# A change to a kernel

A Trainium2 kernel in Tile. Each change is traced through the code before it is run; then its result is given, and at the end why.

## The inputs

From the reference program:

~~~python
D_MODEL = 1024
BATCH = 1
SEQ = 256
DEPTH = 2
N_MIXERS = 2
N_SUBLAYERS = 3
ATTN_HEADS = 8
ATTN_HEAD_DIM = D_MODEL // (2 * ATTN_HEADS)
ATTN_V_DIM = 2 * ATTN_HEAD_DIM
Q_BLOCK = 128
NUM_BUCKETS = 32
MAX_DISTANCE = 128
HGRN_EXPAND = 128
HGRN_HEADS = D_MODEL // HGRN_EXPAND
HGRN_FORGET_DIM = HGRN_HEADS * HGRN_EXPAND
HGRN_HEAD_V = D_MODEL // HGRN_HEADS
HGRN_CHUNK = 64
D_FF = 2816
N_ATTN_LAYERS = (DEPTH + 1) // 2
N_HGRN_LAYERS = DEPTH // 2
EPS = 1e-6
N_ATTN_LAYERS_2 = (DEPTH + 1) // 2
N_CONV_LAYERS = DEPTH // 2
RMS_EPS = 1e-6
HEAD_DIM = 64
N_Q_HEADS = D_MODEL // HEAD_DIM
N_KV_HEADS = 4
GROUP = N_Q_HEADS // N_KV_HEADS
WINDOW = 128
ROT_DIM = HEAD_DIM // 4
ROPE_THETA = 500000.0
QKV_DIM = (N_Q_HEADS + 2 * N_KV_HEADS) * HEAD_DIM
NEG_INF = -1e30
CONV_WIDTH = 3
PEER_HEADS = 8
N_KEYS = 128
N_EXPERTS = N_KEYS * N_KEYS
PEER_TOPK = 16
QUERY_DIM = 256
QUERY_HALF = QUERY_DIM // 2
TOKEN_BLOCK = 128
_drawn_inputs = setup_inputs
def setup_inputs(seed=0):
    out = dict(first_inputs(seed))
    for name, value in second_inputs(seed + 1).items():
        if name != "x":
            out[name + "_2"] = value
    return out
def setup_inputs(seed=0):
    import zlib
    import numpy as np
    out = dict(_drawn_inputs(seed))
    spreads = {}
    factors = {'norm_g': 3.098,
     'attn_q_gain': 8.0,
     'attn_k_gain': 8.0,
     'attn_subln_gain': 5.699,
     'hgrn_out_gain': 8.0,
     'norm_ffn_2': 19.325,
     'attn_q_norm_2': 4.54,
     'attn_k_norm_2': 3.767,
     'attn_sinks_2': 34.984}
    for name, (base, spread) in spreads.items():
        noise = np.random.default_rng([zlib.crc32(name.encode()), seed]).standard_normal(out[name].shape)
        drawn = base * np.exp(spread * noise) if base else spread * noise
        out[name] = jnp.asarray(drawn.astype(out[name].dtype))
    for name, factor in factors.items():
        out[name] = (out[name] * factor).astype(out[name].dtype)
    return out
~~~

## The kernel

This version passes the check below. Parts that the changes do not touch are left out, as marked.

~~~python
import math
from contextlib import ExitStack
import numpy as np
import concourse.bass as bass
import concourse.tile as tile
from concourse import mybir
F32 = mybir.dt.float32
F32R = mybir.dt.float32r
F16 = mybir.dt.float16
U32 = mybir.dt.uint32
I32 = mybir.dt.int32
AF = mybir.ActivationFunctionType
# ... lines 13 to 15 left out
T = 256
D = 1024
KD = D // P
# ... lines 19 to 30 left out
WEIGHTS = {
# ... lines 32 to 37 left out
    "attn2": [("attn2_v", 2), ("attn2_kq", 10), ("attn2_o", 8)],
# ... lines 39 to 47 left out
                    ("lam", 256), ("rel", 8)]:
        PAR[name] = (o, o + n)
        o += n
# ... lines 51 to 58 stand in the diff
def _con_layout():
    o = 0
    for name, n in [("ident", 128), ("iota", 128), ("perm", 128), ("hot", 384), ("win", 256),
# ... lines 62 to 66 left out
def constants():
# ... lines 68 to 77 left out
    for m in range(384):
# ... lines 79 to 84 left out
        else:
            f = np.log(np.float32(d) / np.float32(16)) / np.float32(math.log(8.0)) * np.float32(16)
# ... lines 87 to 112 left out
class Forecast:
    HOP = 0.15
    LOAD = 2.0
    def __init__(self):
        self.clock = dict(pe=0.0, act=0.0, dve=0.0, dma=0.0)
        self.uses = {}
        self.slots = {}
    @staticmethod
    def place(ap):
# ... lines 122 to 124 left out
        hi = lo + sum(st * (n - 1) for st, n in dims[1:]) + 1
        return t, lo, hi
    def entries(self, ap):
        t, lo, hi = self.place(ap)
        name = t.name
        if name not in self.uses:
            meta = getattr(t, "tag_meta", None)
            before = 0.0
            if meta is not None:
                ring = self.slots.setdefault(t.tag, [])
                if len(ring) >= meta.bufs:
                    before = max([0.0] + [x for u in self.uses[ring[-meta.bufs]] for x in u[2:4]])
                ring.append(name)
            self.uses[name] = [[0, 1 << 30, before, before]]
        whole = str(getattr(t, "_space", "")).endswith(bass.MemoryType.PSUM)
# ... lines 140 to 145 stand in the diff
        for ap in ins:
            e = self.entries(ap)
            at = max([at] + [u[2] + self.HOP for u in e[3]])
            touched.append((e, 3))
        for ap in outs:
            e = self.entries(ap)
            at = max([at] + [max(u[2:4]) + (self.HOP if u[4:] != [engine] else 0.0) for u in e[3]])
            touched.append((e, 2))
        end = at + cost
        self.clock[engine] = end
        if engine == "dma":
            end += self.LOAD
        for (name, lo, hi, _), field in touched:
            for u in self.uses[name]:
                if u[0] == lo and u[1] == hi:
                    u[field] = max(u[field], end)
                    u[4:] = [engine]
                    break
            else:
                u = [lo, hi, 0.0, 0.0, engine]
                u[field] = end
                self.uses[name].append(u)
class Seen:
    def __init__(self, engine, name, forecast):
        self.engine, self.name, self.forecast = engine, name, forecast
    def __getattr__(self, op):
# ... lines 172 to 174 left out
        def call(*args, **kw):
# ... lines 176 to 181 left out
            if outs:
                self.forecast.add(self.name, self.cost(op, outs, ins), outs, ins)
# ... lines 184 to 200 left out
class Watched:
    def __init__(self, nc, forecast):
        self.nc = nc
        self.tensor = Seen(nc.tensor, "pe", forecast)
        self.scalar = Seen(nc.scalar, "act", forecast)
        self.vector = Seen(nc.vector, "dve", forecast)
        self.sync = Seen(nc.sync, "dma", forecast)
    def __getattr__(self, name):
        return getattr(self.nc, name)
class Kernel:
    def __init__(self, ctx, tc, a, out, stages):
        self.forecast = Forecast()
        self.ctx, self.tc, self.nc, self.a, self.out = ctx, tc, Watched(tc.nc, self.forecast), a, out
        self.waiting = []
        self.rings = {}
# ... lines 216 to 224 left out
    def go(self, chain):
        try:
            n = next(chain)
        except StopIteration:
            return
        if isinstance(n, tuple):
            self.waiting.append((n, chain))
# ... lines 232 to 238 stand in the diff
            for x in self.waiting:
                engine, *aps = x[0]
                now = clock["pe"]
                if engine != "pe":
                    if clock[engine] > now + BACKLOG:
                        continue
                    now = max(now, clock[engine])
                if self.due(engine, aps) <= now + 0.02:
                    self.waiting.remove(x)
# ... lines 248 to 251 left out
    def force(self):
        if self.waiting:
            x = min(self.waiting, key=lambda x: self.due(x[0][0], x[0][1:]))
            self.forecast.clock["pe"] = max(self.forecast.clock["pe"], self.due(x[0][0], x[0][1:]))
            self.waiting.remove(x)
            self.go(x[1])
        self.tick()
    def run_due(self):
        while True:
# ... lines 261 to 269 left out
    def drain(self):
        while self.pending or self.waiting:
            if self.waiting:
                self.force()
# ... lines 274 to 276 left out
    def make_plan(self):
# ... lines 278 to 292 left out
        for i, x in enumerate(w):
# ... lines 294 to 296 left out
            count[s] = count.get(s, 0) + 1
            if count[s] > 8:
                owed += ADA_RATE.get(s, 0.0)
            while owed >= 1.0 and ada:
# ... lines 301 to 311 left out
    def buffer(self, kind, n, dt):
        more = self.more.get(kind)
        if more is not None and self.owner[n] == self.stage:
# ... lines 315 to 319 left out
    def open_stage(self, stack, s):
        self.stage, self.more, self.turn = s, {}, {}
        for kind, n in zip(("raw", "whi", "wlo"), MORE.get(s, ())):
            self.more[kind] = (stack.enter_context(self.tc.tile_pool(name=f"{s}_{kind}", bufs=n)), n)
# ... lines 324 to 340 left out
    def loads(self):
        while self.n_dma < min(len(self.plan), self.n_proc + BASE["raw"]):
            self.dma_next()
        while self.n_dma < min(len(self.plan), self.n_proc + self.depth["raw"]):
# ... lines 345 to 347 left out
    def proc_next(self):
# ... lines 349 to 351 left out
        while self.n_dma <= self.n_proc:
# ... lines 353 to 365 left out
        else:
# ... lines 367 to 369 left out
            self.ada_done.add(i)
# ... lines 371 to 375 left out
    def take(self, name, i, held=0):
# ... lines 377 to 379 left out
        while self.n_w <= c + self.upcoming() - held and self.proc_next():
# ... lines 381 to 383 left out
        return h.rearrange("p (a b) -> p a b", b=P), l.rearrange("p (a b) -> p a b", b=P)
    def need_ada(self, cols):
        while not all(c in self.ada_done for c in cols):
# ... lines 387 to 393 stand in the diff
        ids = self.roles[role]
        i = ids[self.role_turn[role] % len(ids)]
        self.role_turn[role] += 1
        return self.tile(self.psum, [P, 512], F32, name=f"bank{i}")
    def tile(self, pool, shape, dtype, name, bufs=1):
        ring = self.rings.setdefault((id(pool), name), [])
# ... lines 400 to 406 stand in the diff
                self.go(x[1])
        tile = pool.tile(shape, dtype, name=name, bufs=bufs)
        ring.append(tile.tensor)
# ... lines 410 to 415 left out
    def par(self, name, i=None, n=1):
        o, e = PAR[name]
        return self.params[:, o:e] if i is None else self.params[:, o + i:o + i + n]
# ... lines 419 to 421 left out
    def rsqrt(self, ms):
        v = self.nc.vector
        n = ms.shape[-1]
        r = self.wk.tile([P, 3, 8], F32, name="rsq", bufs=3)
        x, y, b = r[:, 0, :n], r[:, 1, :n], r[:, 2, :n]
        v.tensor_scalar(x, ms, EPS, None, op0=OP.add)
        v.tensor_scalar(b.bitcast(I32), x.bitcast(I32), 1, None, op0=OP.logical_shift_right)
        v.tensor_scalar(y.bitcast(I32), b.bitcast(I32), -1.0, float(0x5f3759df), op0=OP.mult, op1=OP.add)
        v.tensor_scalar(x, x, -0.5, None, op0=OP.mult)
        for _ in range(3):
            v.tensor_mul(b, y, y)
# ... lines 433 to 447 stand in the diff
        return y
    def token_stats(self, ps, sq, w, n):
        for tt in range(2):
            self.nc.tensor.matmul(ps[:, tt * n:tt * n + n], sq[:, tt * P:tt * P + P], w, start=True, stop=True)
    def token_rows(self, ps, rs):
        for tt in range(2):
            self.nc.tensor.matmul(ps[:, tt * P:tt * P + P], rs[:, tt:tt + 1].to_broadcast([P, P]), self.ident,
                                  start=True, stop=True)
    def lead(self, s, ks=slice(0, KD)):
# ... lines 457 to 473 left out
        nc.vector.scalar_tensor_tensor(col(self.gain, 0), col(self.gain, 0), 1.0, col(self.params, g0),
                                       op0=OP.add, op1=OP.mult)
# ... lines 476 to 484 left out
    def squares(self, j):
# ... lines 486 to 489 left out
        else:
            sq = self.wk.tile([P, T], F32, name="sq", bufs=2)
            nc.scalar.activation(sq, self.xt[:, j], AF.Square)
            nc.vector.tensor_add(self.ss, self.ss, sq)
    def squares_pe(self, j):
        nc = self.nc
        if j == 0:
            self.ms = self.bank("ms")
        sq = self.wk.tile([P, T], F32, name="sq", bufs=2)
        nc.scalar.activation(sq, self.xt[:, j], AF.Square)
        for tt in range(2):
            nc.tensor.matmul(self.ms[:, tt:tt + 1], sq[:, tt * P:tt * P + P], self.ones_d,
                             start=j == 0 and tt == 0, stop=j == KD - 1, skip_group_check=True)
    def add(self, j, y, gate):
        if gate is None:
            self.nc.vector.tensor_add(self.xt[:, j], y, self.xt[:, j])
        else:
            self.nc.vector.scalar_tensor_tensor(self.xt[:, j], y, gate[:, j:j + 1], self.xt[:, j],
                                                op0=OP.mult, op1=OP.add)
        if self.next is None:
            self.nc.sync.dma_start(self.out[j], self.xt[:, j])
    def resid(self, j, y, gate):
        self.add(j, y, gate)
        if self.next is not None:
            self.unnormed(j)
            self.squares(j)
    def resids(self, acc, gate):
        y = lambda n: acc[n // 2][:, (n % 2) * T:(n % 2 + 1) * T]
        self.add(0, y(0), gate)
        for n in range(KD):
            if n < KD - 1:
                self.add(n + 1, y(n + 1), gate)
            if self.next is not None:
                self.unnormed(n)
        if self.next is not None:
            for n in range(KD):
                self.squares(n)
    def pair(self, names, cols, role, each=None):
        w = [self.take(*x, n) for n, x in enumerate(names)]
        ps = [self.bank(role) for _ in range(2)]
        for k in range(KD):
            if each is not None:
# ... lines 532 to 536 left out
    def rstd(self):
        if self.ss is not None:
            self.ms = self.bank("ms")
            self.token_stats(self.ms, self.ss, self.ones_d, 1)
        return self.rsqrt(self.ms[:, 0:2])
    def rstd_rows(self, y):
        row = self.bank("ms")
        self.token_rows(row, y)
        self.rs = self.wk.tile([P, T], F32, name="ss", bufs=1)
        self.nc.scalar.activation(self.rs, row[:, :T], AF.Copy)
    def complete(self, p, d):
        nc = self.nc
        nc.vector.tensor_mul(d, p[:, :T], self.rs)
        if self.shift is not None:
# ... lines 551 to 554 left out
    def normed_pair(self, names):
        nc, gain, shift = self.nc, self.gain, self.shift
        ts = {}
        def scaled(k):
            ts[k] = self.wk.tile([P, T], F32, name="t", bufs=3)
            nc.vector.scalar_tensor_tensor(ts[k], self.xt[:, k], gain[:, k:k + 1], self.rs, op0=OP.mult, op1=OP.mult)
        scaled(0)
        def normed(k):
# ... lines 563 to 565 left out
            if shift is None:
                self.halves(xh, xl, t)
            else:
                nc.scalar.activation(xh, t, AF.Identity, bias=shift[:, k:k + 1])
                nc.vector.scalar_tensor_tensor(xl, t, shift[:, k:k + 1], xh.bitcast(F32),
                                               op0=OP.add, op1=OP.subtract)
        return self.pair(names, T, "n", normed)
    def enter(self, names, dest):
# ... lines 574 to 582 left out
        return [self.complete(p, d) for p, d in zip(ps, dest)] + two
# ... lines 584 to 592 left out
    def features(self, name, i, cols=T, role="p"):
        h, l = self.take(name, i)
        ps = self.bank(role)
# ... lines 596 to 603 left out
    def out_proj(self, name, oh, ol, gate, ready=None, **roles):
        self.roles.update(roles)
        acc = [self.bank("acc") for _ in range(4)]
        for k in range(KD):
            while ready is not None and not ready(k):
                self.force()
            if k == KD - 1:
                g = gate() if gate is not None else None
                if self.next is not None:
                    self.lead(self.next)
            h, l = self.take(name, k)
            for n in range(KD):
                if n == KD // 2:
                    self.tick()
                else:
                    self.poll()
                self.mm3(acc[n // 2][:, (n % 2) * T:(n % 2 + 1) * T], h[:, n], l[:, n], oh[:, k], ol[:, k],
                         k == 0 and n % 2 == 0, k == KD - 1, skip=True)
            self.tick()
        self.drain()
        self.resids(acc, g)
    def tokens_v(self, name, dest):
        mm = self.nc.tensor.matmul
        acc = [self.bank("acc") for _ in range(4)]
        for k in range(KD):
            h, l = self.take(name, k)
            h, l = h.rearrange("p a b -> p (a b)"), l.rearrange("p a b -> p (a b)")
            for tt in range(2):
# ... lines 632 to 634 left out
                for part, (x, ws) in enumerate(((self.xh, (h, l)), (self.xl, (h,)))):
                    for w in ws:
                        for f in range(2):
                            mm(acc[2 * tt + f], x[:, k, s], w[:, f * 512:f * 512 + 512],
                               start=k == 0 and part == 0 and w is h, stop=k == KD - 1 and part == 1)
            self.tick()
        for i in range(4):
            self.nc.scalar.activation(dest[:, i // 2, (i % 2) * 512:(i % 2) * 512 + 512], acc[i], AF.Copy)
    def ffn(self, s):
        nc, wk = self.nc, self.wk
        layer, sub = SUB[s]
        self.banks(p=range(4), x=range(4, 8), e=range(4), n=[4, 5], ms=[6, 7])
        with self.tc.tile_pool(name=s, bufs=1) as pool:
# ... lines 648 to 664 left out
            if self.next is not None:
                self.lead(self.next)
            i = 0
            for j in range(KD):
                py = self.bank("x")
                for k in range(KF):
                    if i % 8 == 0:
                        h, l = self.take(s + "_dn", i // 8)
# ... lines 673 to 684 stand in the diff
        for ps, gain, dest in items:
            sq = self.hn.tile([P, T], F32, name="hsq", bufs=6)
            nc.scalar.activation(sq, ps[:, :T], AF.Square)
            x = self.hn.tile([P, T], F32, name="hx", bufs=8)
# ... lines 689 to 720 stand in the diff
        nc.tensor.transpose(tr[:, 0:128], p[:, 0:128], self.ident)
        nc.tensor.transpose(tr[:, 128:256], p[:, 128:256], self.ident)
        nc.tensor.transpose(tr[:, 256:384], p[:, 256:384], self.ident)
        nc.scalar.activation(aT, tr[:, :384], AF.Copy)
    def prepare_attn1(self, dram):
# ... lines 726 to 736 left out
        init = 0.8 - 0.6 * math.exp(-0.3 * SUB["attn1"][0])
# ... lines 738 to 740 left out
        for h in range(8):
            ps = self.bank("x")
# ... lines 743 to 756 left out
        nc.vector.tensor_scalar(lam[:, 5:6], lam[:, 4:5], -init, None, op0=OP.add)
    def attn1(self, s):
        nc, wk, tc = self.nc, self.wk, self.tc
# ... lines 760 to 766 stand in the diff
            nc.vector.tensor_scalar(qg[:, 1:2], self.par("sub"), -0.5 * (1.0 - init), None, op0=OP.mult)
            nc.vector.tensor_scalar(qg[:, 2:3], self.par("kg1"), -0.5, None, op0=OP.mult)
            un = [pool.tile([P, T], F32, name="un", bufs=4) for _ in range(4)]
# ... lines 770 to 772 left out
            qT = pool.tile([P, H, T], F32, name="qT")
            kT = pool.tile([P, H, T], F32, name="kT")
            oh = pool.tile([P, H, T], F32R, name="oh")
            ol = pool.tile([P, H, T], F32R, name="ol")
# ... lines 777 to 783 stand in the diff
                for c in range(2):
                    r = slice(64 * c, 64 * c + 64)
                    ps = self.bank("s")
                    nc.tensor.matmul(ps[:, 0:128], qT[r, h, 0:128], kT[r, h, 0:128], start=True, stop=True)
                    nc.tensor.matmul(ps[:, 128:384], qT[r, h, 128:256], kT[r, h, :], start=True, stop=True)
                    for qt, w in rows:
                        nc.vector.tensor_tensor_reduce(out=p[:, c, w], in0=ps[:, w],
                                                       in1=bias[:, h] if qt else bias[:, h, 128:256],
                                                       scale=1.0, scalar=-3.0e38, op0=OP.add, op1=OP.max,
                                                       accum_out=z[:, 2 * c + qt:2 * c + qt + 1])
                    nc.vector.tensor_scalar(z[:, 4 + 2 * c:6 + 2 * c], z[:, 2 * c:2 * c + 2], -1.0, None, op0=OP.mult)
                    yield "act", z[:, 4 + 2 * c:6 + 2 * c]
                    for qt, w in rows:
# ... lines 797 to 803 stand in the diff
                for qt, w in rows:
                    nc.vector.tensor_scalar(p[:, 1, w], p[:, 1, w], z[:, 14 + qt:15 + qt], None, op0=OP.mult)
# ... lines 806 to 817 stand in the diff
                nc.tensor.matmul(o[:, 128:256], v[:, 1, c], aT[:, 256:384], start=False, stop=True)
                sq = self.hn.tile([P, T], F32, name="hsq", bufs=6)
# ... lines 820 to 827 stand in the diff
                yield "dve", oh[:, h]
                nc.vector.tensor_sub(ol[:, h], t, oh[:, h].bitcast(F32))
                done.add(h)
            self.go(head(2, *first[4:6]))
            self.after(4, lambda: self.go(head(0, *first[0:2])))
# ... lines 833 to 839 stand in the diff
                k = self.features("attn1_qk", 2 * h + 1)
                self.go(head(h, q, k))
                self.tick()
            self.out_proj("attn1_o", oh, ol, lambda: self.gate(*SUB[s], 1.0), lambda k: k in done, r=[3], s=[4])
    def hgrn(self, s):
        nc, wk, tc = self.nc, self.wk, self.tc
# ... lines 846 to 852 stand in the diff
            nc.gpsimd.dma_start(reset, self.con("reset"))
            S = pool.tile([P, H, 4, P], F32, name="S")
            nc.gpsimd.memset(S, 0.0)
# ... lines 856 to 864 left out
            oh = pool.tile([P, H, T], F32R, name="oh")
            ol = pool.tile([P, H, T], F32R, name="ol")
            sg = pool.tile([P, H, T], F32, name="sg")
            def gates(h, f):
# ... lines 869 to 876 left out
                nc.vector.tensor_tensor_scan(g[:, h], reset, e, 0.0, OP.mult, OP.add)
                yield 1
                known.add(h)
            def parts(hs):
# ... lines 881 to 888 left out
                gc, uc, qc = ch(gg), ch(u), ch(qq)
                last = lambda c: gc[:, c::4, 63:64].to_broadcast([P, 4, 64])
                def same():
# ... lines 892 to 898 stand in the diff
                    m = work.tile([P, n], F32, name="m", bufs=4)
                    live.add(m.tensor.name)
                    mv, uv, gv, qv = (view(t, 2 * L) for t in (m, u, gg, qq))
                    ref = gv[:, :, L - 1:L].to_broadcast([P, n // (2 * L), L])
                    nc.vector.tensor_add(mv[:, :, :L], uv[:, :, :L], ref)
                    nc.vector.tensor_sub(mv[:, :, L:], gv[:, :, L:], ref)
                    yield "act", m
# ... lines 906 to 912 stand in the diff
                    live.add(m.tensor.name)
                    mc = ch(m)
                    for c in (0, 2):
                        nc.vector.tensor_add(mc[:, c::4], uc[:, c::4], last(c))
                    yield "act", m
                    for c in (0, 2):
                        nc.scalar.activation(mc[:, c::4], mc[:, c::4], AF.Exp)
                        nc.scalar.activation(mc[:, c + 1::4], gc[:, c + 1::4], AF.Exp)
# ... lines 921 to 927 stand in the diff
                    live.add(m.tensor.name)
                    mc = ch(m)
                    nc.vector.tensor_add(mc[:, 0::4], uc[:, 0::4], last(0))
# ... lines 931 to 933 left out
                    nc.vector.tensor_add(mc[:, 0::4], mc[:, 0::4], last(1))
                    yield "act", m
                    nc.scalar.activation(m, m, AF.Exp)
# ... lines 937 to 943 stand in the diff
                                         start=True, stop=True)
                    nc.scalar.activation(S[:, hs:hs + 4, 1], ps.rearrange("p (a b) -> p a b", b=P), AF.Copy)
                    live.remove(m.tensor.name)
                    scored.update((hs, hs + 2))
                def add_scores(i, a, b):
                    for hp in range(2):
                        ps = self.bank("s")
# ... lines 951 to 955 left out
                        dst = S[:, h0:h0 + 2].rearrange("p h (b w) s -> p (h b) w s", w=2)[:, :, 0]
                        nc.vector.copy_predicated(
# ... lines 958 to 964 stand in the diff
                for hs in (0, 4):
                    while len(known) < hs + 4:
                        yield 1
                    for f in parts(hs):
                        while len(live) >= 4:
                            yield 1
                        self.go(f())
                        yield PACE
# ... lines 973 to 979 stand in the diff
                nc.tensor.matmul(o[:, 0:256], v[:, 0, c], sh[:, 0:256], start=True, stop=False)
                nc.tensor.matmul(o[:, 128:256], v[:, 1, c], sh[:, 256:384], start=False, stop=True)
                sq = self.hn.tile([P, T], F32, name="hsq", bufs=4)
# ... lines 983 to 990 stand in the diff
                yield "dve", oh[:, h]
                nc.vector.tensor_sub(ol[:, h], t, oh[:, h].bitcast(F32))
                done.add(h)
            def silu(h, gp):
# ... lines 995 to 999 left out
                gated.add(h)
                return
                yield
            def heads():
                for h in range(H):
                    while h // 2 * 2 not in scored or h not in gated or h - len(done) >= 4:
# ... lines 1006 to 1016 left out
            for h in range(3, H):
                f = self.features("hgrn_fq", 2 * h)
                self.go(gates(h, f))
                self.tick()
                keep(h, self.features("hgrn_fq", 2 * h + 1))
# ... lines 1022 to 1040 stand in the diff
                cst[n] = pool.tile([P, e - o], F32, name=n)
                nc.gpsimd.dma_start(cst[n], self.con(n))
            qg = pool.tile([P, 2], F32, name="qg")
            nc.vector.tensor_scalar(qg[:, 0:1], self.par("qg2"), -0.5 / math.sqrt(64), None, op0=OP.mult)
# ... lines 1045 to 1047 left out
            acc = [self.bank("e") for _ in range(2)]
            for i in range(2):
                h, l = (x.rearrange("p a b -> p (a b)") for x in self.take("attn2_v", i))
                for kk in range(4):
                    k = 4 * i + kk
                    c = slice(kk * 256, kk * 256 + 256)
                    for tt in range(2):
                        r = slice(tt * P, tt * P + P)
                        for x, w in ((self.xh, h), (self.xh, l), (self.xl, h)):
                            nc.tensor.matmul(acc[tt][:, :256], x[:, k, r], w[:, c], start=k == 0 and x is self.xh
                                             and w is h, stop=k == KD - 1 and x is self.xl)
# ... lines 1059 to 1064 left out
            for tt in range(2):
                nc.scalar.activation(v[:, tt], acc[tt][:, :256], AF.Copy, scale=rstd[:, tt:tt + 1])
# ... lines 1067 to 1069 left out
            nc.scalar.preload_act_table_set(LN_EXP)
            qT = pool.tile([P, 8, T], F32, name="qT")
            kT = pool.tile([P, 2, T], F32, name="kT")
# ... lines 1073 to 1083 stand in the diff
                nc.vector.tensor_mul(a, x, cst["cos"])
# ... lines 1085 to 1095 stand in the diff
                r = slice(64 * c, 64 * c + 64)
                kt = kT[r, j // 4]
                sink = self.par("sinks", qh)
                p = work.tile([P, 384], F32, name="p", bufs=9)
                z = work.tile([P, 10], F32, name="z", bufs=9)
                ps = self.bank("s")
                nc.tensor.matmul(ps[:, 0:128], qT[r, j, 0:128], kt[:, 0:128], start=True, stop=True)
                nc.tensor.matmul(ps[:, 128:384], qT[r, j, 128:256], kt, start=True, stop=True)
                rng = ((0, slice(0, 128), cst["win"][:, 128:256]), (1, slice(128, 384), cst["win"]))
                for qt, w, msk in rng:
                    nc.vector.tensor_tensor_reduce(out=p[:, w], in0=ps[:, w], in1=msk, scale=1.0, scalar=sink,
                                                   op0=OP.add, op1=OP.max, accum_out=z[:, qt:qt + 1])
# ... lines 1108 to 1112 left out
                nc.scalar.activation(z[:, 6:8], z[:, 2:4], AF.Exp, bias=sink)
                yield "dve", z[:, 4:8]
                nc.vector.tensor_add(z[:, 4:6], z[:, 4:6], z[:, 6:8])
# ... lines 1116 to 1126 stand in the diff
                for c in range(2):
                    w = slice(64 * (2 * (j // 4) + c), 64 * (2 * (j // 4) + c) + 64)
                    r = slice(64 * c, 64 * c + 64)
                    nc.tensor.matmul(o[r, 0:256], v[:, 0, w], aT[:, c, 0:256], start=True, stop=False)
                    nc.tensor.matmul(o[r, 128:256], v[:, 1, w], aT[:, c, 256:384], start=False, stop=True)
                nc.scalar.activation(oh[:, j], o[:, :T], AF.Copy)
# ... lines 1133 to 1144 stand in the diff
        with tc.tile_pool(name="conv", bufs=1) as pool, tc.tile_pool(name="convw", bufs=2) as work:
            un = [pool.tile([P, T], F32, name="un", bufs=4) for _ in range(4)]
            first = self.enter([("conv_in", i) for i in range(6)], un)
            part = lambda i: first[i] if i < 6 else self.features("conv_in", i)
            oh = pool.tile([P, 8, T], F32R, name="oh")
            ol = pool.tile([P, 8, T], F32R, name="ol")
            for j in range(8):
# ... lines 1152 to 1159 left out
                nc.vector.scalar_tensor_tensor(y[:, 1:], z[:, :T - 1], w[1], y[:, 1:], op0=OP.mult, op1=OP.add)
                nc.vector.scalar_tensor_tensor(y[:, 2:], z[:, :T - 2], w[0], y[:, 2:], op0=OP.mult, op1=OP.add)
                bp = part(3 * j + 2)
                nc.vector.tensor_mul(y, bp[:, :T], y)
                self.halves(oh[:, j], ol[:, j], y)
            self.out_proj("conv_o", oh, ol, None)
    def peer(self, s):
# ... lines 1167 to 1170 left out
        self.banks(p=range(4), x=range(4, 8), acc=range(4), e=range(4), n=[4, 5], ms=[6, 7])
        with tc.tile_pool(name=s, bufs=1) as pool, tc.tile_pool(name=s + "g", bufs=2) as self.gp:
            slots = pool.tile([P, NJ, T], F32, name="slots")
# ... lines 1174 to 1178 left out
            qT = scratch(4096).rearrange("p (a t) -> p a t", t=T)
# ... lines 1180 to 1190 left out
            first = self.enter([(s + "_q", hp) for hp in range(6)], [qT[:, hp] for hp in range(4)])
# ... lines 1192 to 1194 left out
            ready = [0]
            def keys(hp):
                for tt in range(2):
                    if hp % 4 == 0:
                        sps[tt] = self.bank("x")
                    nc.tensor.matmul(sps[tt][:, (hp % 4) * P:(hp % 4 + 1) * P], qT[:, hp, tt * P:tt * P + P],
                                     sk[:, hp], start=True, stop=True)
                if hp % 4 == 3:
                    for tt in range(2):
                        nc.scalar.activation(sc[:, tt, hp - 3:hp + 1].rearrange("p h n -> p (h n)"), sps[tt], AF.Copy)
                    ready[0] = hp + 1
# ... lines 1206 to 1218 left out
            def choose():
                for hp in range(16):
                    while hp >= ready[0]:
# ... lines 1222 to 1283 left out
                v.tensor_reduce(z, e.rearrange("p t (h n) -> p t h n", n=16), AX.X, OP.add)
# ... lines 1285 to 1290 left out
                for t in range(2):
                    ps = self.bank("x")
# ... lines 1293 to 1299 left out
            def build():
                made, prod = [], []
                for t4 in range(T // 4 + 2):
# ... lines 1303 to 1313 left out
                    if 0 < t4 <= T // 4:
                        n, pm, qh, ql = made.pop(0)
                        ps = self.bank("x")
# ... lines 1317 to 1337 left out
            def steps():
                yield from choose()
                state["chosen"] = True
                yield from build()
            gen = steps()
            credit = [0.0]
            def work(us):
                credit[0] += us
                while credit[0] > 0.0:
                    c = next(gen, None)
                    if c is None:
# ... lines 1349 to 1353 left out
            for hp in range(6):
                if hp > 3:
                    nc.scalar.activation(qT[:, hp], first[hp][:, :T], AF.Copy)
                self.after(1 + hp // 3, lambda hp=hp: keys(hp))
            for hp in range(6, 16):
                ps = self.features(s + "_q", hp)
                nc.scalar.activation(qT[:, hp], ps[:, :T], AF.Copy)
# ... lines 1361 to 1372 left out
            for j in range(NJ):
                work(BUDGET)
                while j >= J_FREE and "chosen" not in state:
# ... lines 1376 to 1379 left out
            while state["t"] < T:
# ... lines 1381 to 1383 left out
            acc = [self.bank("acc") for _ in range(4)]
            made = [0]
            def make(upto):
                while made[0] < min(upto, NJ):
# ... lines 1388 to 1390 left out
            for j in range(NJ):
                make(j + 4)
                h, l = self.take(s + "_v", j)
                for n in range(KD):
                    self.mm3(acc[n // 2][:, (n % 2) * T:(n % 2 + 1) * T], h[:, n], l[:, n],
                             self.xh[:, j % 8, :T], self.xl[:, j % 8, :T], j == 0 and n % 2 == 0, j == NJ - 1, skip=True)
            if self.next is not None:
                self.lead(self.next)
            self.resids(acc, None)
# ... lines 1400 to 1402 left out
    def build(self):
# ... lines 1404 to 1408 left out
        self.psum = pool("psum", 1, space=bass.MemoryType.PSUM)
        self.banks(x=range(4), ms=[7])
        ctx.enter_context(tc.manual_schedule())
        self.make_plan()
        self.ada_done = set()
# ... lines 1414 to 1420 left out
        self.ones_p = const.tile([P, 1], F32, name="ones_p")
        self.eps = const.tile([P, 1], F32, name="eps")
        nc.vector.memset(self.eps, EPS)
        self.halves_w = const.tile([P, 2], F32, name="halves_w")
# ... lines 1425 to 1442 left out
        nc.vector.memset(self.ones_p, 1.0 / P)
        nc.vector.memset(self.halves_w, 0.0)
        nc.vector.memset(self.halves_w[0:64, 0:1], 1.0 / 64)
        nc.vector.memset(self.halves_w[64:128, 1:2], 1.0 / 64)
# ... lines 1447 to 1463 left out
        for s, self.next in zip(self.stages, self.stages[1:] + [None]):
# ... lines 1465 to 1477 left out
def layouts(v):
# ... lines 1479 to 1507 left out
    a["attn2_o"] = cont(v["attn_w_o_2"][0].reshape(16, 64, D)[order].reshape(KD, P, PIECE))
# ... lines 1509 to 1532 left out
def kernel(**inputs):
    import concourse.bacc as bacc
    from concourse.bass_utils import run_bass_kernel_spmd
    arrays = layouts({k: np.asarray(x) for k, x in inputs.items()})
    nc = bacc.Bacc("TRN2", target_bir_lowering=False, num_devices=1)
    aps = {k: nc.dram_tensor(k, x.shape, mybir.dt.from_np(x.dtype), kind="ExternalInput").ap()
           for k, x in arrays.items()}
    out = nc.dram_tensor("y", (KD, P, T), F32, kind="ExternalOutput").ap()
    with tile.TileContext(nc) as tc, ExitStack() as ctx:
        Kernel(ctx, tc, aps, out, STAGES).build()
# ... lines 1543 to 1545 left out
~~~

## The check

Each version is built for the chip and then run in the instruction-level simulator with its race detector on. The run must end, and the outputs must be finite and agree with the reference within bounds. A version can fail by a data race, a semaphore race, a deadlock, NaN or inf, wrong values, a read of memory that it has not written, or a refusal by the build. The simulator fills memory that was never written with NaN and refuses most reads of bytes that still belong to an earlier tile. Tile gives a tile its slot at its first write; tiles of one tag take their slots in the order in which the code first writes them, while other ready work may be reordered; a deadlock over slots is found when the kernel is built.

## Change 1, to the kernel above

~~~diff
--- before.py
+++ after.py
@@ -51,8 +51,8 @@
 _par_layout()
 BASE = {"raw": 3, "whi": 3, "wlo": 3}
 BUDGET = 1.3
-PACE = 2
-BACKLOG = 6.0
+PACE = 1
+BACKLOG = 100.0
 AHEAD = 4
 NPAR = PAR["lam"][0]
 CON = {}
@@ -140,6 +140,8 @@
         return name, lo, hi, [u for u in self.uses[name] if whole or (u[0] < hi and lo < u[1])]
     def ready(self, ap):
         return max([0.0] + [u[2] for u in self.entries(ap)[3]]) + self.HOP
+    def free(self, tensor):
+        return max([0.0] + [x for u in self.uses.get(tensor.name, ()) for x in u[2:4]]) + self.HOP
     def add(self, engine, cost, outs, ins):
         at = self.clock[engine]
         touched = []
@@ -232,7 +234,21 @@
         else:
             self.after(n, lambda: self.go(chain))
     def due(self, engine, aps):
-        return max([0.0] + [self.forecast.ready(x) for x in aps])
+        at = 0.0
+        for x in aps:
+            if isinstance(x, str):
+                ids = self.roles[x]
+                ring = self.rings.get((id(self.psum), f"bank{ids[self.role_turn[x] % len(ids)]}"))
+                if ring:
+                    if any(self.held(w, ring[-1]) for w in self.waiting):
+                        return math.inf
+                    at = max(at, self.forecast.free(ring[-1]))
+            else:
+                at = max(at, self.forecast.ready(x))
+        return at
+    @staticmethod
+    def held(waiting, tensor):
+        return any(not isinstance(a, str) and a.tensor is tensor for a in waiting[0][1:])
     def poll(self):
         clock = self.forecast.clock
         while True:
@@ -387,7 +403,6 @@
             assert self.plan[self.n_proc][0] == "a" or self.n_take == 0, self.plan[self.n_proc]
             self.proc_next()
     def banks(self, **roles):
-        self.stats = None
         self.roles = {r: list(b) for r, b in roles.items()}
         self.role_turn = dict.fromkeys(roles, 0)
     def bank(self, role):
@@ -400,7 +415,7 @@
         if len(ring) >= bufs:
             old = ring.pop(0)
             while True:
-                x = next((x for x in self.waiting if any(a.tensor is old for a in x[0][1:])), None)
+                x = next((x for x in self.waiting if self.held(x, old)), None)
                 if x is None:
                     break
                 self.waiting.remove(x)
@@ -433,15 +448,15 @@
             v.tensor_mul(b, b, x)
             v.scalar_tensor_tensor(y, b, 1.5, y, op0=OP.add, op1=OP.mult)
         return y
-    def rsqrt_t(self, ms):
+    def rsqrt_t(self, ms, bank):
         nc = self.nc
         n = ms.shape[-1]
         r = self.hn.tile([P, 2, 8], F32, name="rsqt", bufs=8)
         y, b = r[:, 0, :n], r[:, 1, :n]
-        yield "act", ms
+        yield "act", ms, bank
         nc.scalar.activation(y, ms, AF.Ln, bias=self.eps)
         nc.scalar.activation(y, y, AF.Exp, scale=-0.5)
-        yield "dve", y
+        yield "dve", y, bank
         nc.vector.tensor_mul(b, y, y)
         nc.vector.scalar_tensor_tensor(b, ms, EPS, b, op0=OP.add, op1=OP.mult)
         nc.vector.scalar_tensor_tensor(y, b, -3.0, y, op0=OP.add, op1=OP.mult)
@@ -673,12 +688,6 @@
                     self.mm3(py[:, :T], h[:, i % 8], l[:, i % 8], gh[:, k], gl[:, k], k == 0, k == KF - 1)
                     i += 1
                 self.resid(j, py[:, :T], gt)
-    def stat_cols(self, n):
-        if self.stats is None:
-            self.stats, self.stat_turn = self.bank("st"), 0
-        c = 8 * (self.stat_turn % 64)
-        self.stat_turn += 1
-        return self.stats[:, c:c + n]
     def head_norm(self, items):
         nc = self.nc
         sqs, xs = [], []
@@ -689,32 +698,30 @@
             nc.scalar.activation(x, ps[:, :T], AF.Copy, scale=gain)
             sqs.append(sq)
             xs.append(x)
-        yield "pe", *sqs
+        yield "pe", "r", *sqs
         n = 4 * len(items)
-        st = self.stat_cols(n)
+        b = self.bank("r")
         for i, sq in enumerate(sqs):
-            self.token_stats(st[:, 4 * i:], sq, self.halves_w, 2)
-        y = yield from self.rsqrt_t(st)
-        yield "act", y
+            self.token_stats(b[:, 4 * i:], sq, self.halves_w, 2)
+        y = yield from self.rsqrt_t(b[:, :n], b)
+        yield "act", y, b
         w = self.hn.tile([P, n, 64], F32, name="rx", bufs=3)
         nc.scalar.activation(w, y[:, :, None].to_broadcast([P, n, 64]), AF.Copy)
         w = w.rearrange("p (a b) c -> p a (b c)", b=2)
-        yield "pe", w
-        b = self.bank("r")
+        yield "pe", w, b
         for i in range(len(items)):
             for tt in range(2):
                 nc.tensor.matmul(b[:, i * T + tt * P:i * T + tt * P + P], w[:, 2 * i + tt], self.ident,
                                  start=True, stop=True)
         for i, (ps, gain, dest) in enumerate(items):
             nc.vector.tensor_mul(dest, xs[i], b[:, i * T:i * T + T])
-    def row_norm(self, sq, w):
-        st = self.stat_cols(2)
-        self.token_stats(st, sq, w, 1)
-        y = yield from self.rsqrt_t(st)
-        yield "pe", y
-        b = self.bank("r")
+    def row_norm(self, sq, w, b):
+        b = b[:, T:]
+        self.token_stats(b, sq, w, 1)
+        y = yield from self.rsqrt_t(b[:, 0:2], b)
+        yield "pe", y, b
         self.token_rows(b, y)
-        return b[:, :T]
+        return b
     def transposed_av(self, p, aT):
         nc = self.nc
         tr = self.bank("t")
@@ -760,7 +767,7 @@
         H = 8
         with tc.tile_pool(name="attn1", bufs=1) as pool, tc.tile_pool(name="attn1w", bufs=2) as work, \
                 tc.tile_pool(name="attn1n", bufs=2) as self.hn:
-            self.banks(p=[0, 1], st=[2], r=[3], s=[4], t=[4], o=[5], e=[0, 1, 3, 4], n=[5, 2], ms=[6, 7], acc=[0, 1, 6, 7])
+            self.banks(p=[0, 1], r=[2, 3], s=[4], t=[4], o=[5], e=[0, 1, 3, 4], n=[5, 2], ms=[6, 7], acc=[0, 1, 6, 7])
             bias, nlam, init = self.bias, self.nlam, self.lambda_init
             qg = pool.tile([P, 3], F32, name="qg")
             nc.vector.tensor_scalar(qg[:, 0:1], self.par("qg1"), -0.5 * 64 ** -0.5, None, op0=OP.mult)
@@ -777,7 +784,7 @@
             done, valued = set(), []
             def head(h, q, k):
                 yield from self.head_norm([(q, qg[:, 0:1], qT[:, h]), (k, qg[:, 2:3], kT[:, h])])
-                yield "pe", qT[:, h], kT[:, h]
+                yield "pe", "s", qT[:, h], kT[:, h]
                 p = work.tile([P, 2, 384], F32, name="p", bufs=3)
                 z = work.tile([P, 16], F32, name="z", bufs=3)
                 rows = ((0, slice(0, 128)), (1, slice(128, 384)))
@@ -797,7 +804,8 @@
                         i = 2 * c + qt
                         nc.scalar.activation(p[:, c, w], p[:, c, w], AF.Exp, bias=z[:, 4 + i:5 + i],
                                              accum_out=z[:, 8 + i:9 + i])
-                    yield "pe", qT[:, h], kT[:, h]
+                    if c == 0:
+                        yield "pe", "s"
                 yield "dve", z[:, 8:12]
                 nc.vector.reciprocal(z[:, 12:16], z[:, 8:12])
                 nc.vector.tensor_scalar(z[:, 14:16], z[:, 14:16], nlam, None, op0=OP.mult)
@@ -806,12 +814,12 @@
                 for qt, w in rows:
                     nc.vector.scalar_tensor_tensor(p[:, 0, w], p[:, 0, w], z[:, 12 + qt:13 + qt], p[:, 1, w],
                                                    op0=OP.mult, op1=OP.add)
-                yield "pe", p[:, 0]
+                yield "pe", "t", p[:, 0]
                 aT = work.tile([P, 384], F32, name="aT", bufs=4)
                 self.transposed_av(p[:, 0], aT)
                 while not valued:
                     yield 1
-                yield "pe", aT, v
+                yield "pe", "o", aT, v
                 o = self.bank("o")
                 c = slice(h * P, h * P + P)
                 nc.tensor.matmul(o[:, 0:256], v[:, 0, c], aT[:, 0:256], start=True, stop=False)
@@ -820,8 +828,8 @@
                 nc.scalar.activation(sq, o[:, :T], AF.Square)
                 x = self.hn.tile([P, T], F32, name="hx", bufs=8)
                 nc.scalar.activation(x, o[:, :T], AF.Copy, scale=qg[:, 1:2])
-                yield "pe", sq
-                rs = yield from self.row_norm(sq, self.ones_p)
+                yield "pe", sq, o
+                rs = yield from self.row_norm(sq, self.ones_p, o)
                 t = wk.tile([P, T], F32, name="t", bufs=3)
                 nc.vector.tensor_mul(t, x, rs)
                 nc.scalar.activation(oh[:, h], t, AF.Copy)
@@ -833,7 +841,7 @@
             self.after(8, lambda: self.go(head(1, *first[2:4])))
             self.tokens_v("attn1_v", v)
             valued.append(True)
-            self.roles.update(r=[3, 6], s=[4, 7])
+            self.roles.update(r=[3, 6], s=[4, 7], o=[5, 2])
             for h in range(3, H):
                 q = self.features("attn1_qk", 2 * h)
                 self.tick()
@@ -846,7 +854,7 @@
         H = 8
         with tc.tile_pool(name="hgrn", bufs=1) as pool, tc.tile_pool(name="hgrnw", bufs=2) as work, \
                 tc.tile_pool(name="hgrnn", bufs=2) as self.hn:
-            self.banks(p=[0, 1], x=[2, 3], s=[2, 3, 6, 7], o=[4], st=[5], r=[4], e=range(4), n=[4, 5], ms=[6, 7], acc=[0, 1, 6, 7])
+            self.banks(p=[0, 1], x=[2, 3], s=[2, 3, 6, 7], o=[4, 5], e=range(4), n=[4, 5], ms=[6, 7], acc=[0, 1, 6, 7])
             lev = pool.tile([P, 8, P], F32, name="lev")
             nc.gpsimd.dma_start(lev.rearrange("p a b -> p (a b)"), self.con("lev"))
             reset = pool.tile([P, T], F32, name="reset")
@@ -892,7 +900,7 @@
                     m = work.tile([P, n], F32, name="m", bufs=4)
                     live.add(m.tensor.name)
                     nc.scalar.activation(m, kk, AF.Exp)
-                    yield "pe", m
+                    yield "pe", "s", m
                     self.go(add_scores(0, m, qq))
                 def level(i):
                     L = 1 << i
@@ -906,7 +914,7 @@
                     nc.scalar.activation(m, m, AF.Exp)
                     yield "dve", m
                     nc.vector.tensor_mul(mv[:, :, L:], mv[:, :, L:], qv[:, :, L:])
-                    yield "pe", m
+                    yield "pe", "s", m
                     self.go(add_scores(i + 1, m, m))
                 def chunks():
                     m = work.tile([P, n], F32, name="m", bufs=4)
@@ -921,7 +929,7 @@
                     yield "dve", m
                     for c in (0, 2):
                         nc.vector.tensor_mul(mc[:, c + 1::4], mc[:, c + 1::4], qc[:, c + 1::4])
-                    yield "pe", m
+                    yield "pe", "s", m
                     self.go(add_scores(7, m, m))
                 def halves():
                     m = work.tile([P, n], F32, name="m", bufs=4)
@@ -937,7 +945,7 @@
                     yield "dve", m
                     mv, qv = view(m, T), view(qq, T)
                     nc.vector.tensor_mul(mv[:, :, P:], mv[:, :, P:], qv[:, :, P:])
-                    yield "pe", m
+                    yield "pe", "s", m
                     ps = self.bank("s")
                     for x in range(4):
                         nc.tensor.matmul(ps[:, x * P:x * P + P], m[:, x * T:x * T + P], m[:, x * T + P:x * T + T],
@@ -958,7 +966,7 @@
                             dst, lev[:, i:i + 1].bitcast(U32).to_broadcast([P, 4, P]),
                             ps.rearrange("p (a b) -> p a b", b=P))
                         if hp == 0:
-                            yield "pe", b
+                            yield "pe", "s", b
                     live.remove(a.tensor.name)
                 return [same] + [lambda i=i: level(i) for i in range(6)] + [chunks, halves]
             def groups():
@@ -973,7 +981,7 @@
                     yield 4
             known, scored, gated, done, live = set(), set(), set(), set(), set()
             def head(h):
-                yield "pe", v, S[:, h]
+                yield "pe", "o", v, S[:, h]
                 o = self.bank("o")
                 c = slice(h * P, h * P + P)
                 sh = S[:, h].rearrange("p a b -> p (a b)")
@@ -983,8 +991,8 @@
                 nc.scalar.activation(sq, o[:, :T], AF.Square)
                 x = self.hn.tile([P, T], F32, name="hx", bufs=5)
                 nc.vector.scalar_tensor_tensor(x, o[:, :T], hog[:, h:h + 1], sg[:, h], op0=OP.mult, op1=OP.mult)
-                yield "pe", sq
-                rs = yield from self.row_norm(sq, self.ones_p)
+                yield "pe", sq, o
+                rs = yield from self.row_norm(sq, self.ones_p, o)
                 t = wk.tile([P, T], F32, name="t", bufs=3)
                 nc.vector.tensor_mul(t, x, rs)
                 nc.scalar.activation(oh[:, h], t, AF.Copy)
@@ -1022,19 +1030,19 @@
                 self.tick()
             self.roles["s"] = [2, 3]
             self.tokens_v("hgrn_v", v)
-            self.roles.update(s=[2, 3, 7], r=[6])
+            self.roles.update(s=[2, 3, 7], o=[4, 5, 6])
             self.go(heads())
             for h in range(H):
                 gp = self.features("hgrn_g", h)
                 self.go(silu(h, gp))
                 self.tick()
-            self.roles.update(s=[3], r=[2])
+            self.roles.update(s=[3], o=[2, 4, 5])
             self.out_proj("hgrn_o", oh, ol, lambda: self.gate(*SUB[s], 1.0), lambda k: k in done)
     def attn2(self, s):
         nc, wk, tc = self.nc, self.wk, self.tc
         with tc.tile_pool(name="attn2", bufs=1) as pool, tc.tile_pool(name="attn2w", bufs=2) as work, \
                 tc.tile_pool(name="attn2n", bufs=2) as self.hn:
-            self.banks(p=[0, 1], v=[0, 1], st=[4], r=[5, 2], s=[6, 3], t=[7], o=[7], e=range(4), n=[4, 5], ms=[6, 7], acc=[0, 1, 2, 3])
+            self.banks(p=[0, 1], v=[0, 1], r=[4, 5, 2], s=[6, 3], t=[7], o=[7], e=range(4), n=[4, 5], ms=[6, 7], acc=[0, 1, 2, 3])
             cst = {}
             for n in ("perm", "win", "cos", "sin"):
                 o, e = CON[n]
@@ -1073,11 +1081,12 @@
             oh = pool.tile([P, 8, T], F32R, name="oh")
             ol = pool.tile([P, 8, T], F32R, name="ol")
             made = [0] * 8
-            done = set()
+            done, turning, scoring = set(), set(), set()
             def rotated(ps, gain, dest, j):
+                turning.add(j)
                 x = work.tile([P, T], F32, name="x", bufs=7)
                 yield from self.head_norm([(ps, gain, x)])
-                yield "pe", x
+                yield "pe", "r", x
                 r = self.bank("r")[:, :T]
                 nc.tensor.matmul(r, cst["perm"], x, start=True, stop=True)
                 a = work.tile([P, T], F32, name="ra", bufs=3)
@@ -1085,11 +1094,15 @@
                 b = work.tile([P, T], F32, name="rb", bufs=3)
                 nc.vector.tensor_mul(b, r, cst["sin"])
                 nc.vector.tensor_add(dest, a, b)
+                turning.discard(j)
                 if j >= 0:
+                    while len(scoring) >= 4:
+                        yield 1
+                    scoring.add(j)
                     aT = work.tile([P, 2, 384], F32, name="aT", bufs=5)
-                    yield "pe", dest, kT
+                    yield "pe", "s", dest, kT
                     self.go(head(j, 0, aT))
-                    yield "dve", dest
+                    yield "pe", "s", dest
                     self.go(head(j, 1, aT))
             def head(j, c, aT):
                 qh = 4 * c + j if j < 4 else 8 + 4 * c + j - 4
@@ -1116,11 +1129,12 @@
                 nc.vector.reciprocal(z[:, 8:10], z[:, 4:6])
                 for qt, w, msk in rng:
                     nc.vector.tensor_scalar(p[:, w], p[:, w], z[:, 8 + qt:9 + qt], None, op0=OP.mult)
-                yield "pe", p
+                yield "pe", "t", p
                 self.transposed_av(p, aT[:, c])
                 made[j] += 1
                 if made[j] == 2:
-                    yield "pe", aT
+                    scoring.discard(j)
+                    yield "pe", "o", aT
                     values(j, aT)
             def values(j, aT):
                 o = self.bank("o")
@@ -1133,12 +1147,14 @@
                 nc.vector.tensor_sub(ol[:, j], o[:, :T], oh[:, j].bitcast(F32))
                 done.add(j)
             def chain(i, ps):
+                while len(turning) >= 6:
+                    self.force()
                 self.go(rotated(ps, qg[:, 1:2] if i < 2 else qg[:, 0:1], kT[:, i] if i < 2 else qT[:, i - 2], i - 2))
             for i in range(10):
                 chain(i, first[i] if i < 4 else self.features("attn2_kq", i))
                 if i > 3:
                     self.tick()
-            self.out_proj("attn2_o", oh, ol, None, lambda k: k in done, r=[5], s=[6])
+            self.out_proj("attn2_o", oh, ol, None, lambda k: k in done, r=[4, 5], s=[6])
     def conv(self, s):
         nc, wk, tc = self.nc, self.wk, self.tc
         self.banks(p=range(4), x=range(4, 8), acc=range(4), e=range(4), n=[4, 5], ms=[6, 7])
~~~

### Trace

1. Hunks in order.
- `PACE` 2→1, `BACKLOG` 6→100: waiting chains are released sooner.
- `Forecast.free`, `due`, `held`: a role string in a yield stands for the next bank of that role; `due` returns `math.inf` if a waiting chain names that bank's last tile.
- `banks`: `self.stats` dropped. `tile`: the ring guard now calls `held`.
- `rsqrt_t(ms, bank)`: both yields name the bank. `stat_cols` removed.
- `head_norm`: one "r" bank holds the statistics, then the rows. `row_norm`: uses `o[:, T:]` for both.
- `attn1`: r=[2,3], later r=[3,6], s=[4,7], o=[5,2]; role strings added; the loop's yield only for c==0.
- `hgrn`: o=[4,5], then [4,5,6], then [2,4,5]; roles st and r removed.
- `attn2`: r=[4,5,2]; sets `turning` (limit 6) and `scoring` (limit 4); `out_proj` r=[4,5].

2. Do the reused banks compute correctly? `head_norm` with two items has n=8. `token_stats(b[:, 4*i:], sq, halves_w, 2)` writes columns 4i..4i+3, so 0..7, each with `start=True, stop=True`. The Trainium skill, "PSUM — Partial Sum Buffer", states that a first matmul clears written-bits and leaves data, so columns 0..3 survive the second item. The last read of `ms` is `scalar_tensor_tensor(b, ms, EPS, b, ...)` into the SBUF tile `rsqt`. The row matmuls overwrite columns 0..511 afterwards and depend on `y` through `w`. Every column read at `b[:, i*T:i*T+T]` is written first. No matmul crosses 512 columns.

3. `row_norm`: `b = b[:, T:]` is columns 256..511 of `o`. The statistics land in 256 and 257, `token_rows` then writes 256..511, and `tensor_mul(t, x, rs)` reads 256 columns. The group on `o[:, 0:256]` and `o[:, 128:256]` is closed, and `sq` and `x` are emitted before `yield "pe", sq, o`. All accesses are to one tile, which Tile serialises across engines by bank. Each vector instruction takes one PSUM input.

4. Can a bank be reallocated while a chain still needs it? Every yield between allocation and last read names it: `"act", ms, bank`, `"dve", y, bank`, `"act", y, b`, `"pe", w, b`, `"pe", sq, o`, `"pe", y, b`. `bank()` goes through `self.tile`, whose loop finds the holder with `self.held(x, old)`, runs it, and searches again. A `head_norm` holder is driven to its final `tensor_mul`, whose next yield names `qT` and `kT` or `x`. An `o` holder is driven to `tensor_mul(t, x, rs)`. A holder never calls `bank()` while it holds one, so the forcing does not nest on the same ring. Lines 435 to 447 of `rsqrt_t` end at the dve segment with `return y`. The guard closes this.

5. Does `math.inf` stall the builder? `force` takes the minimum of `due`. If chain X is infinite, some waiting chain W names that bank. W's tuples from step 4 contain no role string, so W's `due` is finite and the minimum is finite. `clock["pe"]` therefore never becomes infinite. In `poll`, `inf <= now + 0.02` is false and X stays queued.

6. Role names and indices. `hgrn` uses "s" and "o"; `row_norm` no longer asks for "r", and `head_norm` is not called in its printed lines. `attn1` and `attn2` define r, s, t, o. `role_turn[x] % len(ids)` follows resized lists. During `attn1`'s `tokens_v`, acc=[0,1,6,7] is disjoint from r=[2,3], s=t=[4], o=[5]. In its `out_proj`, r=[3], s=[4], o=[5,2] avoid acc, and the acc allocation forces any holder of bank 6. In `hgrn`'s `out_proj`, s=[3] and o=[2,4,5] avoid acc; an earlier `o` on bank 6 is forced out. In `attn2`'s, r=[4,5], s=[6], t=o=[7] avoid acc 0..3. The lines 261 to 269 of `run_due` are left out.

7. Do new r banks overwrite results of `enter`? In `attn1`, `first[4:6]` sit in n=[5,2]. `self.go(head(2, *first[4:6]))` reads both with Square and Copy before its first yield, so bank 2 is free to be retaken. In `attn2`, the passing code already placed statistics in bank 4 and rows in 5 and 2, with `chain(i, first[i])` for i<4; the first "r" allocation now falls at the same program point as the old `stat_cols`, and takes bank 4 as "st" did. No `tick` runs for i≤3. Lines 1059 to 1064 and 1067 to 1069, which produce `first`, are left out.

8. SBUF rings in `attn2`, allocated with `work.tile` and unguarded. `x` has 7 slots: `chain` admits a new chain only when `len(turning) < 6`, and `turning.discard(j)` follows the last read `tensor_mul(a, x, cst["cos"])`. j runs −2..7, all distinct. At most 6 are live. While `turning` is full its chains sit in `waiting`, so `force` advances. `aT` has 5 slots: `scoring` caps at 4, but `scoring.discard(j)` precedes `yield "pe", "o", aT`. A discarded j still holds `aT` until `values`. A sixth live `aT` needs two such j pending plus four scoring, and its first write comes only in `transposed_av`, after scores and softmax. The pending `values` waits only on bank 7, which no chain holds across a yield. `p` and `z` have 9 slots against at most 8 heads.

9. `kT` ordering in `attn2`: head j reads `kT[r, j // 4]`, written by chains i=0 and 1. Those start first, through the same stages. With three r banks and `BACKLOG` 100, `waiting` is scanned in list order, so i=0 stays ahead of i=2; `kT[:, 1]` is first needed at j=4, chain i=6, which is admitted only after an earlier chain has left `turning`. Nothing printed forces the order strictly; it is likely.

10. `attn1` rings. `p` and `z` have 3 slots, allocated after `yield "pe", "s", qT, kT`; their last read is `transposed_av`. Heads 0 to 2 park on `while not valued` holding only `aT` (4 slots). Heads 3..7 arrive one per two projections, so four concurrent `p` needs a long backlog. `hx` (8) and `hsq` (6): two per head plus one in the tail. A longer hold of an r bank delays `sq` readers, yet r keeps two banks until `out_proj`. Overflow could put a slot's write ahead of work that its earlier reader needs on an in-order queue and deadlock at build; it depends on forecast timing that cannot be computed here.

11. The dropped yield at c==1: the chain goes directly to `yield "dve", z[:, 8:12]`, whose four columns were written by the `accum_out` of the Exp instructions. For c==0, `yield "pe", "s"` comes after all reads of `ps`. Correct.

12. `hgrn` with `PACE` 1: `while len(live) >= 4` still caps `m` at its 4 slots, and `live.remove` follows the last read. In `heads`, `h - len(done) >= 4` keeps `hsq` (4) and `hx` (5) within size.

13. Weighing. No certain fault appears. The riskiest new access is the reuse of an r or o bank across several yields, closed by `self.held(x, old)` in `tile` together with the bank named in each yield. The remaining risks are a slot deadlock in `attn1`'s unguarded rings or `aT` in `attn2`, and a reordering around `kT`; all are only possible. The forecast is a pass.

Verdict before the run: it passes the check (chance of passing: 66 in 100).

### Result

The version passed the check.

## Why change 1 passed

A near version deadlocked:

~~~text
DeadlockException: Deadlock detected!
Tile raw_14821 (needed by I-14822, InstDMACopy from kernel.py::178) is waiting for a slot of tag 'raw' (without tag= or offset=, a tile's tag is its name) of pool 'raw' (bufs=3); all of that tag's slots are held by raw_13961, raw_14563, raw_14774.
Tile x_14125 (needed by I-14284, InstTensorTensor from kernel.py::178) is waiting for a slot of tag 'x' (without tag= or offset=, a tile's tag is its name) of pool 'attn2w' (bufs=7); all of that tag's slots are held by x_13931, x_13936, x_13941, x_13946, x_14006, x_14042, x_14081.
[cut]
~~~

From that version to this one:

~~~diff
--- before.py
+++ after.py
@@ -52,6 +52,6 @@
 BASE = {"raw": 3, "whi": 3, "wlo": 3}
 BUDGET = 1.3
-PACE = 2
-BACKLOG = 2.0
+PACE = 1
+BACKLOG = 100.0
 AHEAD = 4
 NPAR = PAR["lam"][0]
@@ -1082,6 +1082,7 @@
             ol = pool.tile([P, 8, T], F32R, name="ol")
             made = [0] * 8
-            done = set()
+            done, turning, scoring = set(), set(), set()
             def rotated(ps, gain, dest, j):
+                turning.add(j)
                 x = work.tile([P, T], F32, name="x", bufs=7)
                 yield from self.head_norm([(ps, gain, x)])
@@ -1094,5 +1095,9 @@
                 nc.vector.tensor_mul(b, r, cst["sin"])
                 nc.vector.tensor_add(dest, a, b)
+                turning.discard(j)
                 if j >= 0:
+                    while len(scoring) >= 4:
+                        yield 1
+                    scoring.add(j)
                     aT = work.tile([P, 2, 384], F32, name="aT", bufs=5)
                     yield "pe", "s", dest, kT
@@ -1129,4 +1134,5 @@
                 made[j] += 1
                 if made[j] == 2:
+                    scoring.discard(j)
                     yield "pe", "o", aT
                     values(j, aT)
@@ -1142,4 +1148,6 @@
                 done.add(j)
             def chain(i, ps):
+                while len(turning) >= 6:
+                    self.force()
                 self.go(rotated(ps, qg[:, 1:2] if i < 2 else qg[:, 0:1], kT[:, i] if i < 2 else qT[:, i - 2], i - 2))
             for i in range(10):
~~~

The weakest place was the ring of tag 'x' in `attn2`. `x = work.tile([P, T], F32, name="x", bufs=7)` is allocated straight from the pool, so the guard in `self.tile`, which runs a waiting holder before its slot is reused, does not cover it. Ten chains start (`for i in range(10)`), and each holds its `x` from the write in `head_norm`, across `yield "pe", "r", x`, to `tensor_mul(a, x, cst["cos"])`. The near version had no cap. Its message shows x_14125, needed by I-14284, waiting on tag 'x' (bufs=7) with seven holders listed.

The rule comes from the code and the message: a tag has `bufs` slots, and an eighth live tile waits for a release. Under `tc.manual_schedule()` the releasing read likely stood behind I-14284 in the vector queue; the message does not name it. The 'raw' wait is likely downstream.

This version closes it with `while len(turning) >= 6: self.force()`. `turning.add(j)` precedes the allocation and `turning.discard(j)` follows the last read, so at most 6 of 7 slots are live in program order. The earlier passing kernel ran ten chains uncapped; it was likely protected by timing, since its chains took an "r" bank only at the row matmuls and the `perm` matmul and held none across a yield. Which differing line suffices alone was not run.

On a chip. No chip run of this version is shown, and a pass in the simulator leaves that open.

The trace in hindsight. The forecast was right. Step 8 decided it: at most 6 live `x` against 7 slots. Step 4 holds, but its line numbers are off: `rsqrt_t` runs from line 436 to its `return y` at line 448, all printed. Step 8's "waits only on bank 7" is false as worded: `yield "pe", "o", aT` also waits for `aT`. Step 10 gives `transposed_av` as the last read of `p` and `z`; it reads only `p`, and `z` is last read before `yield "pe", "t", p[:, 0]`. Steps 6 and 7 rested partly on left-out lines (`run_due`, the source of `first`). Step 9's `kT` order and the `aT`, `p`, `hx` and `hsq` overflows of steps 8 and 10 rested on forecast timing. The pass settles those for this built schedule only: no slot deadlock, no unwritten read.

To carry over. When a change makes interleaved generator chains wait longer, count for each tag allocated outside the ring guard how many tiles can be live between first write and last read, and find the line that caps that count at or below `bufs`.
